# A change to a kernel

A Trainium2 kernel in raw Bass. Each change is traced through the code before it is run; then its result is given, and at the end why.

## The inputs

From the reference program:

~~~python
D_MODEL = 1024
BATCH = 1
SEQ = 1024
DEPTH = 1
DEC_BATCH = 8
DEC_SEQ = 8
PAST_LEN = 2048
PAGE_SIZE = 128
N_Q_HEADS = 8
N_KV_HEADS = 2
HEAD_DIM = 64
WINDOW = 128
ATTN_BLOCK = 128
N_MLSTM_HEADS = 4
MLSTM_HEAD_DIM = 128
MLSTM_CHUNK = 64
N_GROUPS = 4
EXPERTS_PER_GROUP = 8
N_EXPERTS = N_GROUPS * EXPERTS_PER_GROUP
TOP_K = 2
D_EXPERT = 512
MOE_BLOCK = 128
EPS = 1e-6
NEG_INF = -1e30
ATTN_Q_W = N_Q_HEADS * HEAD_DIM
ATTN_KV_W = N_KV_HEADS * HEAD_DIM
MLSTM_W = N_MLSTM_HEADS * MLSTM_HEAD_DIM
SPLITS = [ATTN_Q_W, ATTN_KV_W, ATTN_KV_W, MLSTM_W, MLSTM_W, MLSTM_W, MLSTM_W, N_MLSTM_HEADS, N_MLSTM_HEADS, D_MODEL, D_MODEL]
D_IN_PROJ = sum(SPLITS)
kernel_name = "hybrid_swa_mlstm_hmoe_step"
_drawn_inputs = setup_inputs
def setup_inputs(seed: int = 0) -> dict:
    key = jax.random.key(seed)
    ks = jax.random.split(key, 32)
    f32 = jnp.float32
    L = DEPTH
    H, dm = N_MLSTM_HEADS, MLSTM_HEAD_DIM
    w_buf = min(WINDOW, PAST_LEN)
    def nrm(k, shape, scale):
        return jax.random.normal(k, shape, f32) * scale
    return {
        "x_prompt": nrm(ks[0], (BATCH, SEQ, D_MODEL), 1.0),
        "x_sample": nrm(ks[1], (DEC_BATCH, DEC_SEQ, D_MODEL), 1.0),
        "cache_k": nrm(ks[2], (L, DEC_BATCH, w_buf, N_KV_HEADS, HEAD_DIM), 1.0),
        "cache_v": nrm(ks[3], (L, DEC_BATCH, w_buf, N_KV_HEADS, HEAD_DIM), 1.0),
        "state_C": nrm(ks[4], (L, DEC_BATCH, H, dm, dm), 0.1),
        "state_n": nrm(ks[5], (L, DEC_BATCH, H, dm), 0.1),
        "state_m": nrm(ks[6], (L, DEC_BATCH, H), 1.0),
        "attn_norm_w": 1.0 + nrm(ks[7], (L, D_MODEL), 0.02),
        "w_in": nrm(ks[8], (L, D_MODEL, D_IN_PROJ), D_MODEL ** -0.5),
        "q_norm_w": 1.0 + nrm(ks[9], (L, HEAD_DIM), 0.02),
        "k_norm_w": 1.0 + nrm(ks[10], (L, HEAD_DIM), 0.02),
        "attn_sinks": nrm(ks[11], (L, N_Q_HEADS), 0.5),
        "mlstm_i_bias": nrm(ks[12], (L, H), 0.1),
        "mlstm_f_bias": jnp.linspace(3.0, 6.0, H, dtype=f32)[None] + nrm(ks[13], (L, H), 0.1),
        "mlstm_norm_w": 1.0 + nrm(ks[14], (L, MLSTM_W), 0.02),
        "w_proj_attn": nrm(ks[15], (L, ATTN_Q_W, D_MODEL), ATTN_Q_W ** -0.5),
        "w_proj_mlstm": nrm(ks[16], (L, MLSTM_W, D_MODEL), MLSTM_W ** -0.5),
        "w_out": nrm(ks[17], (L, D_MODEL, D_MODEL), D_MODEL ** -0.5),
        "ffn_norm_w": 1.0 + nrm(ks[18], (L, D_MODEL), 0.02),
        "w_router_group": nrm(ks[19], (L, D_MODEL, N_GROUPS), D_MODEL ** -0.5),
        "b_router_group": nrm(ks[20], (L, N_GROUPS), 0.01),
        "w_router_expert": nrm(ks[21], (L, D_MODEL, N_EXPERTS), D_MODEL ** -0.5),
        "b_router_expert": nrm(ks[22], (L, N_EXPERTS), 0.01),
        "w_gate_e": nrm(ks[23], (L, N_EXPERTS, D_MODEL, D_EXPERT), D_MODEL ** -0.5),
        "w_up_e": nrm(ks[24], (L, N_EXPERTS, D_MODEL, D_EXPERT), D_MODEL ** -0.5),
        "w_down_e": nrm(ks[25], (L, N_EXPERTS, D_EXPERT, D_MODEL), D_EXPERT ** -0.5),
    }
def setup_inputs(seed=0):
    import zlib
    import numpy as np
    out = dict(_drawn_inputs(seed))
    spreads = {}
    factors = {'b_router_expert': 2.808}
    for name, (base, spread) in spreads.items():
        noise = np.random.default_rng([zlib.crc32(name.encode()), seed]).standard_normal(out[name].shape)
        drawn = base * np.exp(spread * noise) if base else spread * noise
        out[name] = jnp.asarray(drawn.astype(out[name].dtype))
    for name, factor in factors.items():
        out[name] = (out[name] * factor).astype(out[name].dtype)
    return out
~~~

## The kernel

This version passes the check below. Parts that the changes do not touch are left out, as marked.

~~~python
from contextlib import ExitStack, contextmanager
from dataclasses import dataclass
from typing import Callable
import concourse.bass as bass
import numpy as np
from concourse import mybir
F32 = mybir.dt.float32
F32R = mybir.dt.float32r
I32 = mybir.dt.int32
BF16 = mybir.dt.bfloat16
U32 = mybir.dt.uint32
ALU = mybir.AluOpType
ACT = mybir.ActivationFunctionType
AX = mybir.AxisListType
P = 128
D = 1024
KD = D // P
TP = 1024
TS = 64
SB, ST = 8, 8
T = TP + TS
# ... lines 22 to 41 left out
MAXB = NE + (2 * T) // SLOTS
# ... lines 43 to 54 left out
    def __init__(self, eng, sem, base=0):
        self.eng, self.sem, self.base, self.n = eng, sem, base, 0
# ... lines 57 to 66 left out
    def sem(name):
        made.append(nc.alloc_semaphore(name=name))
        return made[-1]
# ... lines 70 to 78 left out
def project(nc, a, S):
    with ExitStack() as ctx:
        sem = ctx.enter_context(stage_semaphores(nc, S["left"]))
# ... lines 82 to 85 left out
        w_ring, w_hi, w_lo = ([sb(f"{n}0", [P, KD, width[0]], dt), nc.alloc_sbuf_tensor_at(f"{n}1", [P, KD, CW], dt, offset=room + i * ring)]
# ... lines 87 to 92 left out
        side = [nc.alloc_sbuf_tensor_at("f_side0", [P, KD - 1, P], F32R, offset=nc.sbuf_base - 4 * (3 * D - 2 * T)),
                nc.alloc_sbuf_tensor_at("f_side1", [P, 1, P], F32R, offset=S["mixed_at"] + 4 * (2 * half + 2 * T))]
        junk = early[:, 0:D]
        f_tile = [early[:, (1 + u) * D:(2 + u) * D].rearrange("p (k t) -> p k t", k=KD) for u in range(2)]
        r_f, r_x = (S["mixed"][0:H, 2 * half + i * T:2 * half + (i + 1) * T] for i in range(2))
        r_m, r_b = (early[0:H, i * T:(i + 1) * T] for i in range(2))
        r_i, gates = sb("row_i", [H, T]), sb("gate_rows", [P, T])
        if_tok = nc.alloc_sbuf_tensor_at("if_tok", [P, NT + 1, 64], F32, offset=room + 3 * ring)
# ... lines 101 to 134 left out
        seqs = lambda ap: ap[:, TP:T].rearrange("h (c t) -> h c t", t=ST)
# ... lines 136 to 138 left out
        with nc.Block() as block:
# ... lines 140 to 173 left out
            def _(sp):
# ... lines 175 to 177 left out
                def store(n):
# ... lines 179 to 182 left out
                    sp.dma_start(a["proj"][TP:T, columns(n, CW)], stage[v][:TS, NT, :]).then_inc(stored[v], 16)
# ... lines 184 to 319 left out
            def _(dve):
# ... lines 321 to 349 left out
                first = lambda ap: ap[:, TP:T:ST]
# ... lines 351 to 372 left out
                def difference_rows():
# ... lines 374 to 376 left out
                    for dst, src in ((m_last, r_m), (b_last, r_b)):
                        rows.link(dve.tensor_copy(dst[:, 0:8], src[:, P - 1:TP:P]))
                        rows.link(dve.tensor_copy(dst[:, 8:16], src[:, TP + ST - 1:T:ST]))
# ... lines 380 to 433 left out
            def _(pe):
                pe.wait_ge(ms_ready, 6)
                def product(cc, v, t, w=CW):
                    b, r = 3 * v + t % 3, tile_rows(t)
                    pe.wait_ge(free[b], 3 * cc + t // 3 + 1)
                    if t == NT:
                        for k in range(KD):
                            if k:
                                pe.matmul(banks[b][:r, :w], f_hi[:, k, TP:T], w_lo[v][:, k, 0:w], start=False, stop=False)
                            ins = pe.matmul(banks[b][:, :w], f_side(slice(k, k + 1)).rearrange("p o t -> p (o t)"), w_hi[v][:, k, 0:w], start=(k == 0), stop=(k == KD - 1))
                            if k == 0:
                                pe.matmul(banks[b][:r, :w], f_hi[:, k, TP:T], w_lo[v][:, k, 0:w], start=False, stop=False)
# ... lines 446 to 528 left out
def mix_prompt(nc, a, S):
    with ExitStack() as ctx:
        sem = ctx.enter_context(stage_semaphores(nc, S["left"]))
        sb = lambda n, s, dt=F32: ctx.enter_context(nc.sbuf_tensor(n, s, dt))
        ps = lambda n, c: ctx.enter_context(nc.psum_tensor(n, [P, c], F32))
        GB, XA, XB, XC = S["gate_banks"], ps("xa", 1024), ps("xb", 1024), ps("xc", 512)
        sb("gate_weights", [P, 4 * KD * P])
        used = S["room_at"]
        def place(name, shape):
            nonlocal used
            used += 4 * int(np.prod(shape[1:]))
            return nc.alloc_sbuf_tensor_at(name, shape, F32, offset=used - 4 * int(np.prod(shape[1:])))
# ... lines 541 to 558 left out
        e_sb = [sb(f"gate{c}", [P, n]) for c, (_, n) in enumerate(GCH)]
# ... lines 560 to 588 left out
        with nc.Block() as block:
            @block.sync
            def _(sp):
# ... lines 592 to 619 left out
                def ahead():
                    sp.dma_start(a["k_prompt"][0, 0].rearrange("t h d -> t (h d)"), kn[:]).then_inc(s["outs"], 16)
                    sp.dma_start(a["v_prompt"][0, 0].rearrange("t h d -> t (h d)"), vs[1][:]).then_inc(s["outs"], 16)
                    for m, (o, n) in enumerate(MERGE_COLS):
                        for i in range(2):
                            sp.dma_start(S["gate"][m][:, i, 0:n], a["gates"][KD * i, :, o:o + n]).then_inc(S["gate_loaded"][m], 16)
# ... lines 626 to 656 left out
            def _(act):
# ... lines 658 to 663 left out
                def gate(t, step):
# ... lines 665 to 678 left out
                def tile(t, u, tt, next_head):
# ... lines 680 to 687 left out
                    gate(t, 0)
# ... lines 689 to 698 left out
                    gate(t, 1)
                    gate(t, 2)
# ... lines 701 to 703 left out
                    gate(t, 3)
# ... lines 705 to 716 left out
                    gate(t, 4)
# ... lines 718 to 730 left out
                    gate(t, 5)
# ... lines 732 to 847 left out
            def _(pe):
# ... lines 849 to 864 left out
                def gate(t, step, halfway=None):
# ... lines 866 to 878 left out
                def tile(t, u, tt, _):
# ... lines 880 to 888 left out
                    gate(t, 0)
# ... lines 890 to 910 left out
                    gate(t, 1)
                    gate(t, 2)
# ... lines 913 to 920 left out
                    gate(t, 3)
# ... lines 922 to 926 left out
                    gate(t, 4)
# ... lines 928 to 944 left out
                    gate(t, 5, turn_n if at(t, NT - 1) else None)
                tiles(pe, tile)
def sample_and_merge(nc, a, S, R):
    NK = WIN + TS
    with ExitStack() as ctx:
        sem = ctx.enter_context(stage_semaphores(nc))
        sb = lambda n, s, dt=F32: ctx.enter_context(nc.sbuf_tensor("s_" + n, s, dt))
        ps = lambda n, c: ctx.enter_context(nc.psum_tensor("s_" + n, [P, c], F32))
        at = lambda n, s, dt, o: nc.alloc_sbuf_tensor_at(n, s, dt, offset=o)
        XG, XA, XB, XC, AB, MB = ps("xg", 1024), ps("xa", 1024), ps("xb", 512), ps("xc", 512), ps("attn_bank", 512), ps("mlstm_bank", 512)
        pt = sb("proj_tile", [TS, CTOK])
        base = S["f_lo_at"]
        Cs = at("s_C_states", [P, SB, H, NL], F32, base)
        kc, vc = (at(f"s_cache_{n}", [P, SB, P], F32, base + 4 * SB * (H * NL + i * P)) for i, n in enumerate("kv"))
        qm = at("s_mq_seq", [P, H, SB, TS], F32, base + 4 * SB * (H * NL + 2 * P))
        cb = at("s_c_rows", [TS, H, TS], F32, base + 4 * SB * (H * NL + 2 * P + H * TS))
        kcT = sb("cache_kT", [P, SB, P])
        sq, qn, kn = sb("qk_square", [TS, CV]), sb("q_normed", [TS, G, P]), sb("k_normed", [TS, P])
        ssq, rs = sb("qk_ssq", [TS, HQ + HKV]), sb("qk_rs", [TS, HQ + HKV])
        qT, mqT, mkT, knT = sb("qT", [P, SB, G, ST]), sb("mqT", [P, H, TS]), sb("mkT", [P, H, TS]), sb("knT", [P, TS])
        gcol = S["gcol"][:, NT * 16:(NT + 1) * 16]
        gi, p_i, cols = sb("row_ids", [P, 4], I32), sb("partition_id", [P, 1], I32), sb("row_cols", [P, 4])
        g_hot, sink4 = sb("g_one_hot", [P, G]), sb("sink_pick", [P, HKV, G])
        slope, sinkc = sb("slope", [P, HKV]), sb("sink_col", [P, HKV])
        late = sb("late_room", [P, 9 * P + 8 * NK])
        late_at = nc.sbuf_base - 4 * (9 * P + 8 * NK)
        dist, dist_i, bad = (at("s_" + n, [P, 3, P], dt, late_at + 4 * 3 * P * i) for i, (n, dt) in enumerate((("dist", F32), ("dist_i", I32), ("invalid", F32))))
        bias, s_sb = (at("s_" + n, [P, 4, NK], F32, late_at + 4 * (9 * P + 4 * NK * i)) for i, n in enumerate(("bias", "scores")))
        n_rows = sb("n_rows", [SB * H, DM])
        mx, nmx, dsink, den, esink = (sb(n, [P, 4]) for n in ("mx", "nmx", "dsink", "den", "esink"))
        pTc, pTn, o_sb = sb("cache_probsT", [P, 4, P]), sb("new_probsT", [TS, 4, P]), sb("attn", [P, 4, DH])
        arg, sw = sb("decay", [TS, H, TS]), sb("weighted_scores", [TS, H, TS])
        V1, hn = sb("V1", [TS, H, NL]), sb("h_num", [TS, H, NL])
        wvm = [sb(f"wv_seq{u}", [TS, H, NL]) for u in range(2)] + [at("s_wv_seq2", [TS, H, NL], F32, late_at + 4 * 2 * KD * P), hn]
        win_m, seq_hot = sb("w_in_seq", [TS, SB, H]), sb("seq_one_hot", [TS, SB])
        hh, sq2, eo = sb("h", [TS, H, DM]), qn, sb("e_mo", [TS, H, DM])
        d4, ss2, rs2 = sb("den_mlstm", [TS, H]), sb("h_ssq", [TS, H]), sb("h_rs", [TS, H])
        TILE = 4 * KD * P
        w_raw = [S["w_proj0"]["raw"], S["w_ring1_raw"]]
        w_lo, w_hi = ([S["w_proj0"][n], at(f"g_w_{n}1", [P, KD, P], dt, S["room_at"] + TILE * (2 + i))]
                      for i, n, dt in ((0, "lo", F32R), (1, "hi", F32R)))
        for ring, i, n, dt in ((w_raw, 0, "w_raw", F32), (w_lo, 0, "w_lo", F32R), (w_hi, 1, "w_hi", F32R)):
            ring.append(at(f"g_{n}2", [P, KD, P], dt, late_at + TILE * i))
        def slot(n):
            return n % 2 if n < KD else (0, 2, 1)[(n - KD) % 3]
        def loads_until(n):
            return sum(slot(i) == slot(n) for i in range(1, n + 1))
        merged0 = R.merged0
        mixed, x_lo, x_hi = S["mixed"][:].rearrange("p (k t) -> p k t", k=KD), S["x_lo"], S["x_hi"]
        PARTS = [(4 * i, o, n) for o, n in ((0, 2 * P), (2 * P, 3 * P), (5 * P, 3 * P), (TP, TS)) for i in range(2)]
        FIRST_UNITS, UNITS = 2 * KD, 3 * KD
        def unit(m):
            if m < FIRST_UNITS:
                f, s = divmod(m, 2)
# ... lines 999 to 1004 stand in the diff
            ss2_ready rs2_ready wv_ready st_upd C_done oT_full attnT_ready hh_ready hT_full hT_ready m0_hi_ready early_hi_ready
            x_hi_ready x_lo_ready w_hi_ready w_lo_ready a_full a_taken m_full m_taken gate_own merged""".split()
        s = {n: sem("ms_" + n) for n in names}
        w_loaded, e_loaded = S["w_proj_loaded"], S["gate_loaded"]
        kview = lambda name: a[name][0].rearrange("b k h d -> k b (h d)")
        two = lambda ap: ap.rearrange("p (h e) -> p h e", h=2)
        def update_banks(b):
            return (XA[:, 0:2 * NL], XA[:, 512:512 + 2 * NL]) if b % 2 == 0 else (XB[:, 0:2 * NL], XG[:, 512:512 + 2 * NL])
        with nc.Block() as block:
            @block.sync
            def _(sp):
                def load_w(n):
                    cols = slice(n % KD * P, (n % KD + 1) * P)
                    for dst, view in proj_parts(a, w_raw[slot(n)]):
                        sp.dma_start(dst, view[:, :, cols]).then_inc(w_loaded[slot(n)], 16)
                def load_gates(m):
                    f, _, o, n, _ = unit(m)
                    for i in range(2):
                        sp.dma_start(gate[m % 3][:, i, 0:n], a["gates"][f + KD * i, :, o:o + n]).then_inc(e_loaded[m % 3], 16)
                def again(m):
                    sp.wait_ge(s["m_full"], m + 1)
                    if m >= FIRST_UNITS:
                        if m < UNITS - 3:
                            load_w(unit(m)[1] + 3)
                    elif m % 2:
                        load_w(KD + 2 if m == FIRST_UNITS - 1 else m // 2 + 2)
                    if m < UNITS - 3:
                        sp.wait_ge(s["merged"], m + 1)
                        load_gates(m + 3)
                def states_out(b):
                    sp.wait_ge(s["C_done"], b + 1)
                    sp.dma_start(a["C_sample"][0, b].rearrange("h d e -> d h e"), Cs[:, b, :, 0:DM]).then_inc(s["outs"], 16)
                def load_out(k):
                    sp.dma_start(R.w_out[:, k, :], a["w_out"][0].rearrange("(k p) c -> p k c", p=P)[:, k, :]).then_inc(R.w_out_loaded[k], 16)
                sp.dma_start(pt[:], a["proj"][TP:T, :]).then_inc(s["pt_loaded"], 16)
                for c in range(3):
                    sp.wait_ge(S["gates_stored"][c], 16 * 2 * NT)
                load_gates(2)
                sp.dma_start(kc[:], kview("cache_k")).then_inc(s["kc_loaded"], 16)
                sp.dma_start(n_rows[:], a["state_n"][0].rearrange("b h d -> (b h) d")).then_inc(s["n_loaded"], 16)
                sp.dma_start(cb[:], a["row_c"][:, TP:T].unsqueeze(0).broadcast_to([TS, H, TS])).then_inc(s["cb_loaded"], 16)
                for m in range(4):
# ... lines 1047 to 1073 left out
                for m in range(FIRST_UNITS + 1, UNITS - 3):
# ... lines 1075 to 1150 left out
                act.copy(pTc[:].rearrange("p c q -> p (c q)"), XA[:, 0:512]).then_inc(s["pTc_ready"], 1)
                w_split(4)
                weighted(2)
                x_split(5)
                act.wait_ge(s["hh0_ready"], 1)
                act.activation(sq2[:], hh[:], ACT.Square, scale=DM ** -0.5).then_inc(s["sq2_ready"], 1)
                weighted(3)
                w_split(5)
                w_split(6)
                weighted(4)
                weighted(5)
                w_split(7)
                weighted(6)
                weighted(7)
                x_split(6)
                w_split(8)
                x_split(7)
                act.wait_ge(s["n_turned"], 1)
                act.copy(n_rows[:], XC[0:SB * H, 256:256 + DM]).then_inc(s["n_out_ready"], 1)
                for n in range(9, 2 * KD):
                    w_split(n)
                    if n == 12:
                        act.wait_ge(s["outs"], 16 * (3 + 3 * SB))
                        act.wait_ge(s["merged"], FIRST_UNITS)
                        act.copy(R.m0_hi[:], merged0[:, 0, :, :]).then_inc(s["m0_hi_ready"], 1)
                    if n > 12:
                        k = EARLY_K[n - 13]
                        act.wait_ge(R.w_out_loaded[k], 16)
                        act.copy(R.w_out_hi[:, k, :], R.w_out[:, k, :]).then_inc(s["early_hi_ready"], 1)
            @block.vector
            def _(dve):
                own = Own(dve, s["dve_own"])
                L = own.link
                def x_split(i):
                    k, o, n = PARTS[i]
                    dve.wait_ge(s["x_hi_ready"], i - 3)
                    dve.tensor_tensor(x_lo[:, k:k + 4, o:o + n], mixed[:, k:k + 4, o:o + n], x_hi[:, k:k + 4, o:o + n].bitcast(F32), ALU.subtract).then_inc(s["x_lo_ready"], 1)
                def w_split(n):
                    dve.wait_ge(s["w_hi_ready"], n)
                    dve.tensor_tensor(w_lo[slot(n)][:], w_raw[slot(n)][:], w_hi[slot(n)][:].bitcast(F32), ALU.subtract).then_inc(s["w_lo_ready"], 1)
                def join(m):
                    f, _, o, n, _ = unit(m)
                    g = gate[m % 3]
# ... lines 1194 to 1199 stand in the diff
                    if m < FIRST_UNITS:
                        by_tile = lambda ap: ap.rearrange("p (t c) -> p t c", c=P)
                        dst, x, y = merged0[:, o // P:(o + n) // P, f, :], by_tile(g[:, 0, 0:n]), by_tile(g[:, 1, 0:n])
                    else:
                        dst, x, y = S["featT"][:, f, 0:n], g[:, 0, 0:n], g[:, 1, 0:n]
                    dve.tensor_tensor(dst, x, y, ALU.add).then_inc(s["merged"], 1)
                dve.wait_ge(s["numbers_ready"], 1)
                for c, (shift, mask) in enumerate(((0, ST - 1), (3, G - 1), (5, 3))):
                    L(dve.tensor_scalar(gi[:, c:c + 1], p_i[:], shift, mask, ALU.logical_shift_right, ALU.bitwise_and))
                L(dve.tensor_copy(cols[:, 0:3], gi[:, 0:3]))
                L(dve.scalar_tensor_tensor(cols[:, 3:4], cols[:, 2:3], float(ST), cols[:, 0:1], ALU.mult, ALU.add))
                for g in range(G):
                    L(dve.tensor_scalar(g_hot[:, g:g + 1], cols[:, 1:2], float(g), None, ALU.is_equal))
                L(dve.tensor_scalar(slope[:, 0:1], g_hot[:, 0:1], -0.5, None, ALU.mult))
                for g in range(1, G):
                    L(dve.scalar_tensor_tensor(slope[:, 0:1], g_hot[:, g:g + 1], -2.0 ** -(g + 1), slope[:, 0:1], ALU.mult, ALU.add))
                L(dve.tensor_scalar(slope[:, 1:2], slope[:, 0:1], 2.0 ** -G, None, ALU.mult))
                join(0)
                w_split(1)
                join(1)
                dve.wait_ge(s["sq_ready"], 1)
                dve.reduce_sum(ssq[:], sq[:].rearrange("p (h d) -> p h d", d=DH), axis=AX.X).then_inc(s["ssq_ready"], 1)
                dve.wait_ge(s["ids_ready"], 1)
                L(dve.tensor_tensor(win_m[:], bc(gcol[:TS, 12:12 + H], 1, SB), bc(seq_hot[:], 2, H), ALU.mult))
                dve.sem_inc(s["win_ready"], 1)
                L(dve.tensor_tensor(sink4[:], S["sink"][:].rearrange("p (v g) -> p v g", g=G), bc(g_hot[:], 1, HKV), ALU.mult))
                L(dve.reduce_sum(sinkc[:], sink4[:], axis=AX.X))
                join(2)
                dve.wait_ge(s["rs_ready"], 1)
                L(dve.tensor_tensor(qn[:].rearrange("p g (v d) -> p v g d", v=HKV), pt[:, CQ:CK].rearrange("p (v g d) -> p v g d", v=HKV, g=G),
                                    bc(rs[:, 0:HQ].rearrange("p (v g) -> p v g", g=G), 3, DH), ALU.mult))
                L(dve.tensor_tensor(kn[:].rearrange("p (v d) -> p v d", v=HKV), pt[:, CK:CV].rearrange("p (v d) -> p v d", v=HKV),
                                    bc(rs[:, HQ:HQ + HKV], 2, DH), ALU.mult))
                dve.tensor_tensor(kn[:], kn[:], S["kw"][:TS].rearrange("p v d -> p (v d)"), ALU.mult).then_inc(s["qkn_ready"], 1)
                dve.wait_ge(s["mT_full"], 1)
                dve.wait_ge(s["ACT_T_ready"], 1)
                dve.tensor_copy(mkT[:], XB[:, 256:512].rearrange("p (h t) -> p h t", h=H)).then_inc(s["DVE_T_ready"], 1)
                dve.wait_ge(s["nT_full"], 1)
                dve.tensor_copy(Cs[:, :, :, DM], XC[:, 256:256 + SB * H].rearrange("p (b h) -> p b h", h=H)).then_inc(s["n_ready"], 1)
                for b in range(SB):
                    ins = dve.tensor_copy(qm[:, :, b, b * ST:(b + 1) * ST], mqT[:, :, b * ST:(b + 1) * ST])
                ins.then_inc(s["qm_ready"], 1)
# ... lines 1242 to 1341 left out
                dve.tensor_tensor(S["hT"][:, :, TP:T], XC[:, 0:256].rearrange("p (h t) -> p h t", h=H), bc(S["mnw"][:], 2, TS), ALU.mult).then_inc(s["hT_ready"], 1)
# ... lines 1343 to 1350 left out
                for m in range(FIRST_UNITS, UNITS):
# ... lines 1352 to 1355 left out
                    if m == UNITS - 5:
                        dve.wait_ge(s["m0_hi_ready"], 1)
                        dve.tensor_tensor(R.m0_lo[:], merged0[:, 0, :, :], R.m0_hi[:].bitcast(F32), ALU.subtract)
                    elif UNITS - 5 < m < UNITS - 1:
                        i = m - (UNITS - 4)
# ... lines 1361 to 1364 left out
            def _(pe):
                I = S["ident"]
                halves = [slice(0, DH), slice(DH, P)]
                def merge(m):
# ... lines 1369 to 1371 left out
                    for i, (bank, name) in enumerate(((AB, "a"), (MB, "m"))):
# ... lines 1373 to 1487 left out
                for m in range(FIRST_UNITS, UNITS):
# ... lines 1489 to 1496 left out
class Room:
    def __init__(self, nc, at, size):
        self.nc, self.at, self.end = nc, at, at + size
    def place(self, name, shape, dt=F32, size=4):
# ... lines 1501 to 1503 left out
        return self.nc.alloc_sbuf_tensor_at(name, shape, dt, offset=at)
def route(nc, a, S, R, room, banks, sem, first_gate_hi):
    sb = lambda n, s, dt=F32: room.place("r_" + n, s, dt)
    Y, (XT, LG, RK) = banks[0:2], banks[2:]
    m_at = room.at
    w_out, w_r = R.w_out, nc.alloc_sbuf_tensor_at("w_router", [P, KD, NG + NE], F32, offset=R.spare_at)
    m_both, xh_both = sb("merged", [P, 4 * KD * P]), sb("xh", [P, 2 * D])
    m_hi, m_lo = ([nc.alloc_sbuf_tensor_at(f"r_merged_{n}{u}", [P, KD, P], F32R, offset=m_at + 4 * KD * P * (2 * i + u)) for u in range(2)]
                  for i, n in enumerate(("hi", "lo")))
    w_hi, w_lo = R.w_out_hi, R.w_out_lo
    assert m_at + 16 * KD * P == R.w_hi_at + 4 * KD * D + 16 * KD * P
    free = lambda i: S["featT"][:, :, (3 + i) * P + TS:(4 + i) * P + TS]
    square_out, xhT, ffn_w = (free(i) for i in range(3))
    down1 = R.w_out[:, KD // 2:KD, :].rearrange("p k d -> p (k d)")
    junk = down1[:, 2 * KD * P:3 * KD * P]
    xh = [xh_both[:, u * D:(u + 1) * D] for u in range(2)]
    by_k = lambda ap: ap.rearrange("p (k t) -> p k t", k=KD)
    bias = sb("b_router", [P, NG + NE])
    ssq, rs = sb("ssq", [P, 1]), sb("rs", [P, 1])
    rev, iota_i = sb("falling", [P, NE]), sb("iota_i", [P, P], I32)
    lg, ge, gs = sb("lg", [P, NG + NE]), sb("g_exp", [P, NG]), sb("g_sum", [P, 1])
    m1, m2, ng, dm, gh = (sb(n, [P, 1]) for n in ("m1", "m2", "neg_gmax", "m2_m1", "pick"))
    ghot, em, sc = sb("g_hot", [P, NG]), sb("e_masked", [P, NE]), sb("scored", [P, NE])
    hot = sb("expert_hot", [P, 2, NT + 1, NE])
    both, before = sb("both", [P, NT + 1, NE]), sb("before", [P, NT + 2, NE])
    upper = nc.alloc_sbuf_tensor_at("upper", [P, P], F32, offset=R.spare_at + 4 * KD * (NG + NE))
    cnt, nb, incl, start, home = (sb(n, [P, NE]) for n in ("count", "n_extra", "incl", "extra_row", "home_row"))
    NX = -(-T // SLOTS) - 1
    limits = sb("block_limits", [P, NX])
    NR, MAIN = NT + 1, NT - 1
    pick = junk[:, 0:2 * NR * NE].rearrange("p (j t e) -> p j t e", j=2, e=NE)
    rank, home_row, extra, dest = (sb(n, [P, 2 * NR]) for n in ("rank", "home_of", "extra_of", "dest_f"))
    by_choice = lambda ap: ap[:].rearrange("p (j t) -> p j t", j=2)
    hot_tok = sb("hot_token", [P, 2, NR, NE])
    lg2, ge2 = sb("lg_pair", [P, 2, NG + NE]), sb("g_exp_pair", [P, 2, NG])
    p1, p2, png, pdm, pgs, pgh, pw = (sb("pair_" + n, [P, 2]) for n in ("m1", "m2", "neg_gmax", "m2_m1", "g_sum", "pick", "sum"))
    pghot, pem, psc = sb("pair_g_hot", [P, 2, NG]), sb("pair_masked", [P, 2, NE]), sb("pair_scored", [P, 2, NE])
    tok = sb("token_ids", [P, NT + 1])
    row = sb("iota_row", [P, P])
    s_hot = down1[:, 0:2 * (NT + 1) * SLOTS].rearrange("p (i s) -> p i s", s=SLOTS)
    over = junk[:, 0:NE * NX].rearrange("p (e k) -> p e k", k=NX)
    x_loaded = [sem(f"r_x_loaded{t}") for t in range(NT + 1)]
    names = """small_loaded m_hi_ready m_ready w_hi_ready w_lo_ready y_full x2_ready ssq_ready rs_ready pool_own dve_own dve_once xh_ready
# ... lines 1547 to 1552 stand in the diff
    def choices_in_order(dve):
        own = Own(dve, order_own)
        L = own.link
        low_row, high_row, swap = rank[:, 0:NR], rank[:, NR:], extra[:, 0:NR]
        w, moved = [R.weight[:, :, j] for j in range(2)], [home_row[:, j * NR:(j + 1) * NR] for j in range(2)]
        dve.wait_ge(R.numbers_ready, 1)
        dve.tensor_tensor(low_row, dest[:, 0:NR], dest[:, NR:], ALU.min)
        dve.tensor_tensor(high_row, dest[:, 0:NR], dest[:, NR:], ALU.max)
        L(dve.tensor_tensor(swap, dest[:, 0:NR], dest[:, NR:], ALU.is_gt))
        dve.tensor_tensor(moved[0], w[0], swap, ALU.mult)
        L(dve.tensor_tensor(moved[1], w[1], swap, ALU.mult))
        dve.tensor_tensor(w[0], w[0], moved[0], ALU.subtract)
        L(dve.tensor_tensor(w[1], w[1], moved[1], ALU.subtract))
        dve.tensor_tensor(w[0], w[0], moved[1], ALU.add)
        dve.tensor_tensor(w[1], w[1], moved[0], ALU.add)
        first_of_last, to_end, late = gs[:], m1[:], home_row[:, 0:NR]
        L(dve.tensor_scalar(to_end, incl[:, NE - 1:NE], NE - 1.5, 0.5, ALU.add, ALU.mult))
        L(dve.tensor_scalar(to_end, to_end, 1.5 * 2.0 ** 23, None, ALU.add))
        L(dve.tensor_scalar(to_end, to_end, -1.5 * 2.0 ** 23, None, ALU.add))
        L(dve.tensor_scalar(first_of_last, to_end, 2.0 * SLOTS, float(SLOTS), ALU.mult, ALU.add))
        L(dve.tensor_scalar(to_end, first_of_last, -1.0, float(MAXB * SLOTS), ALU.mult, ALU.add))
        L(dve.tensor_scalar(late, high_row, first_of_last, to_end, ALU.is_ge, ALU.mult))
        L(dve.tensor_tensor(high_row, high_row, late, ALU.add))
        dve.tensor_copy(R.row_of, rank[:]).then_inc(R.ordered, 1)
    R.choices_in_order = choices_in_order
    stored = [sem(f"r_stored{u}") for u in range(2)]
    perm = "(p k) c -> p k c"
    def merged(t, r):
        if t < 5:
            return R.merged0[:, t, :, 0:r]
        return S["featT"][:, :, (t - 5) * P:(t - 5) * P + r]
    def tiles(eng, body):
        with eng.Fori(0, NT // 2) as tt:
            for u in range(2):
                body(2 * tt + u, u, tt, P)
        body(NT, 0, NT // 2, TS)
    def on_sync(sp):
        sp.sem_inc(s["xn_stored"], 2)
        for dst, src in ((w_r[:, :, 0:NG], a["w_router_group"][0].rearrange(perm, p=P)),
                         (w_r[:, :, NG:NG + NE], a["w_router_expert"][0].rearrange(perm, p=P)),
                         (bias[:, 0:NG], a["b_router_group"].broadcast_to([P, NG])),
                         (bias[:, NG:NG + NE], a["b_router_expert"].broadcast_to([P, NE])),
                         (ffn_w, by_k(a["ffn_norm_w"].broadcast_to([P, D])))):
            sp.dma_start(dst, src).then_inc(s["small_loaded"], 16)
        def load_x(t):
            src = a["x_sample"].rearrange("b t d -> (b t) d") if t == NT else a["x_prompt"][0, t * P:(t + 1) * P, :]
            sp.dma_start(R.x2[:tile_rows(t), t, :], src).then_inc(x_loaded[t], 16)
        for t in range(4):
            load_x(t)
        load_expert(sp, a, R, 0, 0, (0, 1))
        for t in range(NT + 1):
            u, r = t % 2, tile_rows(t)
            if t + 4 <= NT:
                sp.wait_ge(s["m_ready"], t + 1)
                load_x(t + 4)
            sp.wait_ge(s["xh_ready"], t + 1)
            sp.dma_start(a["xh2"][t * P:t * P + r, :], xh[u][:r]).then_inc(stored[u], 16)
            sp.wait_ge(stored[u], 16 * (t // 2) + 16)
            sp.sem_inc(s["xn_stored"], 1)
        sp.wait_ge(s["y_full"], NT + 1)
        load_expert(sp, a, R, 1, 1, (0,))
        load_expert(sp, a, R, 0, 0, (2,))
        sp.wait_ge(R.xb_loaded[0], 16)
        load_expert(sp, a, R, 1, 1, (1,))
        sp.wait_ge(R.rows_known, 1)
# ... lines 1618 to 1623 stand in the diff
        pool.memset(R.token_of[:, MAXB:MAXB + 2], 0)
        pool.memset(before[:, 0, :], 0.0)
        c.link(pool.memset(upper[:], 1.0))
        c.link(pool.affine_select(out=upper[:], in_=upper[:], pattern=[[1, P]], compare_op=ALU.is_gt, fill=0.0, base=0, channel_multiplier=-1))
        c.link(pool.iota(iota_i[:], pattern=[[-1, P]], base=NE, channel_multiplier=0))
        c.link(pool.tensor_copy(rev[:], iota_i[:, 0:NE]))
        c.link(pool.iota(iota_i[:], pattern=[[1, P]], base=0, channel_multiplier=0))
        c.link(pool.tensor_copy(row[:], iota_i[:]))
        c.link(pool.iota(iota_i[:, 0:NE], pattern=[[SLOTS, NE]], base=0, channel_multiplier=0))
        c.link(pool.tensor_copy(home[:], iota_i[:, 0:NE]))
        c.link(pool.iota(iota_i[:, 0:NX], pattern=[[SLOTS, NX]], base=SLOTS, channel_multiplier=0))
        c.link(pool.tensor_copy(limits[:], iota_i[:, 0:NX]))
        c.link(pool.iota(iota_i[:, 0:NT + 1], pattern=[[P, NT + 1]], base=0, channel_multiplier=1))
        c.link(pool.tensor_copy(tok[:], iota_i[:, 0:NT + 1]))
        c.link(pool.affine_select(out=tok[:, NT:NT + 1], in_=tok[:, NT:NT + 1], pattern=[[0, 1]], compare_op=ALU.is_ge,
                                  fill=0.0, base=TS - 1, channel_multiplier=-1))
        def body(t, u, tt, r):
            pool.wait_ge(s["ssq_ready"], t + 1)
            pool.tensor_tensor(ssq[:r], ssq[:r], S["eps"][:r, 0:1], ALU.add).then_inc(s["pool_own"], 1)
            pool.wait_ge(s["pool_own"], t + 1)
            pool.tensor_tensor(rs[:r], ssq[:r], S["minus_half"][:r, 0:1], ALU.pow).then_inc(s["rs_ready"], 1)
        tiles(pool, body)
        pool.wait_ge(s["home_ready"], 1)
        pool.wait_ge(s["xn_stored"], NT + 3)
        for u in range(2):
            pool.tensor_copy(R.idx[u][:], R.token_of[:, u:u + 1]).then_inc(s["idx_ready"], 1)
        for u in range(2):
            pool.wait_ge(s["idx_ready"], u + 1)
            pool.indirect_dma_start(R.xb[u][:], None, a["xh2"], bass.IndirectOffsetOnAxis(ap=R.idx[u][:, 0:1], axis=0)).then_inc(R.xb_loaded[u], 16)
    def on_scalar(act):
        def stationary(t):
            r = tile_rows(t)
            if t >= 2:
                act.wait_ge(s["y_full"], t - 1)
            act.copy(m_hi[t % 2][:, :, 0:r], merged(t, r)).then_inc(s["m_hi_ready"], 1)
        def square(t):
            r = tile_rows(t)
            act.wait_ge(s["x2_ready"], t + 1)
            act.activation(square_out[:r], by_k(R.x2[:r, t, :]), ACT.Square, scale=float(D) ** -0.5, accum_out=ssq[:r]).then_inc(s["ssq_ready"], 1)
        def exps(t, r):
            act.wait_ge(s["ng_ready"], t + 1)
            act.activation(ge[:r], lg[:r, 0:NG], ACT.Exp, bias=ng[:r], accum_out=gs[:r]).then_inc(s["gexp_ready"], 1)
# ... lines 1666 to 1685 left out
    def on_vector(dve):
# ... lines 1687 to 1702 left out
            dve.wait_ge(s["xn_stored"], t + 1)
            dve.scalar_tensor_tensor(by_k(xh[u][:r]), by_k(x2), rs[:r, 0:1], ffn_w[:r], ALU.mult, ALU.mult).then_inc(s["xh_ready"], 1)
        def turned(t, u, r):
            dve.wait_ge(s["xt_full"], t + 1)
            dve.tensor_copy(xhT[:, :, 0:r], XT[:, :].rearrange("p (k t) -> p k t", k=KD)[:, :, 0:r]).then_inc(s["xhT_ready"], 1)
        def choose(t, r):
            own = Own(dve, s["dve_own"], t * K)
            L = own.link
            at = lambda ap: row_of(ap, t, r)
            dve.wait_ge(s["lg_full"], t + 1)
            L(dve.tensor_tensor(lg[:r], LG[:r, 0:NG + NE], bias[:r], ALU.add))
            g, e3 = lg[:r, 0:NG], lg[:r, NG:].rearrange("p (g e) -> p g e", g=NG)
            L(dve.reduce_max(m1[:r], g, axis=AX.X))
            dve.tensor_scalar(ng[:r], m1[:r], -1.0, None, ALU.mult).then_inc(s["ng_ready"], 1)
            L(dve.tensor_scalar(ghot[:r], g, m1[:r, 0:1], None, ALU.is_equal))
            L(dve.tensor_tensor(ghot[:r], ghot[:r], rev[:r, 0:NG], ALU.mult))
            L(dve.reduce_max(gh[:r], ghot[:r], axis=AX.X))
            L(dve.tensor_scalar(ghot[:r], ghot[:r], gh[:r, 0:1], None, ALU.is_equal))
            L(dve.tensor_scalar(ghot[:r], ghot[:r], 1.0, -NEG, ALU.subtract, ALU.mult))
            L(dve.tensor_tensor(em[:r].rearrange("p (g e) -> p g e", g=NG), e3, bc(ghot[:r], 2, EPG), ALU.add))
            for j, m in enumerate((m1, m2)):
                h = at(hot[:, j])
                L(dve.reduce_max(m[:r], em[:r], axis=AX.X))
                L(dve.scalar_tensor_tensor(sc[:r], em[:r], m[:r, 0:1], rev[:r], ALU.is_equal, ALU.mult))
                L(dve.reduce_max(gh[:r], sc[:r], axis=AX.X))
                L(dve.tensor_scalar(h, sc[:r], gh[:r, 0:1], None, ALU.is_equal))
                if j == 0:
                    L(dve.scalar_tensor_tensor(em[:r], h, 2 * NEG, em[:r], ALU.mult, ALU.add))
            dve.tensor_tensor(dm[:r], m2[:r], m1[:r], ALU.subtract).then_inc(s["dm_ready"], 1)
            L(dve.tensor_tensor(at(both), at(hot[:, 0]), at(hot[:, 1]), ALU.add))
            nxt = before[:, NT + 1] if r == TS else before[:, bass.ds(t + 1, 1)].rearrange("p o e -> p (o e)")
            cur = before[:, NT] if r == TS else before[:, bass.ds(t, 1)].rearrange("p o e -> p (o e)")
            bth = both[:, NT] if r == TS else both[:, bass.ds(t, 1)].rearrange("p o e -> p (o e)")
            L(dve.tensor_tensor(nxt, cur, bth, ALU.add))
            w1, w2 = (R.weight[:r, NT, j:j + 1] if r == TS else R.weight[:r, bass.ds(t, 1), j:j + 1].rearrange("p o e -> p (o e)") for j in range(2))
            dve.wait_ge(s["d_exp_ready"], t + 1)
            L(dve.scalar_tensor_tensor(m1[:r], dm[:r], 1.0, gs[:r], ALU.add, ALU.mult))
            L(dve.reciprocal(w1, m1[:r]))
            L(dve.tensor_tensor(w2, w1, dm[:r], ALU.mult))
            dve.sem_inc(s["tile_done"], 1)
            assert own.n == K, own.n
        def step(t, u, r):
# ... lines 1745 to 1751 stand in the diff
        stationary(1)
        dve.wait_ge(s["small_loaded"], 16 * 5)
        dve.wait_ge(s["consts"], 13)
        residual(0, 0, P)
        turned(0, 0, P)
        for t in range(1, NT):
            step(t, t % 2, P)
        once = Own(dve, s["dve_once"])
        L = once.link
        def ranks(banks, t0, nt):
            counted = banks[:, 0:nt * NE].rearrange("p (t e) -> p t e", e=NE)
            for j in range(2):
                L(dve.tensor_tensor(pick[:, j, t0:t0 + nt], counted, hot[:, j, t0:t0 + nt], ALU.mult))
            L(dve.reduce_sum(by_choice(rank)[:, :, t0:t0 + nt], pick[:, :, t0:t0 + nt], axis=AX.X))
        def one_hots(t0, nt):
            for j in range(2):
                ins = dve.tensor_tensor(s_hot[:, j * NR + t0:j * NR + t0 + nt], bc(by_choice(rank)[:, j, t0:t0 + nt], 2, SLOTS),
                                        bc(row[:, 0:SLOTS], 1, nt), ALU.is_equal)
                L(ins)
            dve.sem_inc(s["s_hot_ready"], 1)
        def tokens(t0, nt):
            for j in range(2):
                L(dve.tensor_tensor(hot_tok[:, j, t0:t0 + nt], hot[:, j, t0:t0 + nt], bc(tok[:, t0:t0 + nt], 2, NE), ALU.mult))
        def looked_up(dst, rows, t0, nt):
            for j in range(2):
                L(dve.tensor_tensor(pick[:, j, t0:t0 + nt], bc(rows[:], 1, nt), hot[:, j, t0:t0 + nt], ALU.mult))
            L(dve.reduce_sum(by_choice(dst)[:, :, t0:t0 + nt], pick[:, :, t0:t0 + nt], axis=AX.X))
        def first_ranks():
            looked_up(home_row, home, 0, MAIN)
            dve.wait_ge(s["ranks_full"], 1)
            ranks(RK, 0, MAIN)
        residual(NT, 0, TS, first_ranks)
        tokens(0, MAIN)
        turned(NT, 0, TS)
        one_hots(0, MAIN)
        dve.wait_ge(s["lg_full"], NR)
        L(dve.tensor_tensor(lg2[:, 0], LG[:, 0:NG + NE], bias[:], ALU.add))
        L(dve.tensor_tensor(lg2[:TS, 1], LG[:TS, 64:64 + NG + NE], bias[:TS], ALU.add))
        g, e3 = lg2[:, :, 0:NG], lg2[:, :, NG:].rearrange("p t (g e) -> p t g e", g=NG)
        L(dve.reduce_max(p1[:], g, axis=AX.X))
        dve.tensor_scalar(png[:], p1[:], -1.0, None, ALU.mult).then_inc(s["ng_ready"], 1)
        L(dve.tensor_tensor(pghot[:], g, bc(p1[:], 2, NG), ALU.is_equal))
# ... lines 1794 to 1841 left out
    def on_tensor(pe):
# ... lines 1843 to 1898 left out
        R.spare_products = spare_products
        pe.wait_ge(s["tile_done"], MAIN)
        count(RK, 0, MAIN).then_inc(s["ranks_full"], 1)
# ... lines 1902 to 1919 left out
def load_expert(sp, a, R, e, u, parts=(0, 1, 2)):
# ... lines 1921 to 1923 left out
def experts(nc, a, S, R, room, banks, sem):
# ... lines 1925 to 1931 left out
    def place(name, shape, dt=F32):
        nonlocal used
        used += 4 * int(np.prod(shape[1:]))
        assert used <= 4 * KD * T
        return nc.alloc_sbuf_tensor_at("e_" + name, shape, dt, offset=S["featT_at"] + used - 4 * int(np.prod(shape[1:])))
# ... lines 1937 to 1940 left out
    low = [[nc.alloc_sbuf_tensor_at(f"e_w_lo{u}{i}", [P, PIECE * 2], F32R, offset=R.w_at[u][i]) for i in range(3)] for u in range(2)]
    NR, NX = NT + 1, MAXB - NE
    def spare(name, shape, dt, size):
        nonlocal used
        used += size * int(np.prod(shape[1:]))
        assert used <= 4 * KD * T and used % 4 == 0
        return nc.alloc_sbuf_tensor_at("e_" + name, shape, dt, offset=S["featT_at"] + used - size * int(np.prod(shape[1:])))
# ... lines 1948 to 1953 left out
    iota_i = nc.alloc_sbuf_tensor_at("e_iota_i", [P, SLOTS], I32, offset=at)
    cmp = nc.alloc_sbuf_tensor_at("e_compared", [1, NX, NE], BF16, offset=at)
    bx = nc.alloc_sbuf_tensor_at("e_block_expert_f", [1, NX], F32, offset=at + 2 * NX * NE)
    dest_f = nc.alloc_sbuf_tensor_at("e_dest_f", [P, 2 * NR], F32, offset=b_tok_at)
    label = nc.alloc_sbuf_tensor_at("e_token_label", [SLOTS, 2 * NX], F32, offset=b_tok_at)
# ... lines 1959 to 1962 left out
    R.numbers_ready = s["numbers_ready"]
    rows_loaded = [[sem(f"e_rows_loaded{n}{t}") for t in range(NR)] for n in range(2)]
    first_added, second_added, y_stored = sem("e_first_added"), sem("e_second_added"), sem("e_y_stored")
    wide = [[nc.alloc_sbuf_tensor_at(f"rows{u}{i}", [P, 4, D], F32, offset=R.w_at[u][i]) for i in range(2)] for u in range(2)]
    rows = [[wide[n][t // 4][:, t % 4, :] for t in range(NT)] + [xb[1 - n][:TS, :]] for n in range(2)]
    hi_ready, lo_ready, done = ([sem(f"e_{n}_{i}") for i in ("gate", "up", "down")] for n in ("w_hi_ready", "w_lo_ready", "done"))
# ... lines 1969 to 2066 left out
    R.first_hi, R.first_hi_ready = hi(GATE, 0, 0), hi_ready[GATE]
# ... lines 2068 to 2097 left out
        def step(b, u, tt, before, end=False):
# ... lines 2099 to 2294 left out
        sem = ctx.enter_context(stage_semaphores(nc))
# ... lines 2296 to 2329 left out
SCRATCH = [("proj", (T, CTOK)), ("gates", (NGT, P, T)), ("xh2", (T, D)), ("expert_rows", ((MAXB + 1) * SLOTS, D)),
           ("row_c", (H, T))]
class Routing:
    pass
def build(nc, a):
    def alloc(ctx, name, shape, dt=F32):
        return ctx.enter_context(nc.sbuf_tensor(name, shape, dt))
    def placed(ctx, name, shape):
        tensor = alloc(ctx, name, shape)
        return tensor, nc.sbuf_base - 4 * int(np.prod(shape[1:]))
    with ExitStack() as ctx:
        ctx.enter_context(nc.allow_non_contiguous_dma(reason="small vectors and edge columns"))
        S = {"ident": alloc(ctx, "ident", [P, P]), "ones": alloc(ctx, "ones", [P, P]),
             "minus_half": alloc(ctx, "minus_half", [P, 16]), "eps": alloc(ctx, "eps", [P, 16]),
             "placed": placed, "left": []}
        S["featT"], S["featT_at"] = placed(ctx, "featT", [P, KD, T])
        f_lo, f_lo_at = placed(ctx, "f_lo_room", [P, KD * T])
        S["f_lo_at"] = f_lo_at
        S["f_hi"], S["f_lo"] = (nc.alloc_sbuf_tensor_at(n, [P, KD, T], F32R, offset=at) for n, at in (("f_hi", S["featT_at"]), ("f_lo", f_lo_at)))
        S["attn_nw"] = alloc(ctx, "attn_nw", [P, KD])
        mixed, mixed_at = placed(ctx, "mixed", [P, KD * T])
        S["mixed"], S["mixed_at"] = mixed, mixed_at
        S["x_hi"], S["x_lo"] = (nc.alloc_sbuf_tensor_at(f"mixed_{n}", [P, KD, T], F32R, offset=at) for n, at in (("hi", S["featT_at"]), ("lo", mixed_at)))
        S["w_proj0"] = {}
        R = Routing()
        R.x2, S["room_at"] = placed(ctx, "x2", [P, NT + 1, D])
        for i, n, dt in ((0, "raw", F32), (0, "lo", F32R), (1, "hi", F32R)):
            S["w_proj0"][n] = nc.alloc_sbuf_tensor_at(f"w_proj0_{n}", [P, KD, P], dt, offset=S["room_at"] + 4 * KD * P * i)
        S["first_proj_tile"] = nc.alloc_sbuf_tensor_at("first_proj_tile", [P, CTOK], F32, offset=S["room_at"])
        R.merged0 = nc.alloc_sbuf_tensor_at("merged0", [P, 5, KD, P], F32, offset=S["room_at"] + 16 * D)
        R.w_out = nc.alloc_sbuf_tensor_at("w_out", [P, KD, D], F32, offset=f_lo_at)
        R.spare_at = f_lo_at + 4 * KD * D
        R.w_out_loaded = [nc.alloc_semaphore(name=f"w_out_loaded{k}") for k in range(KD)]
        for i, name in enumerate(("attnT", "hT")):
            S[name] = mixed[:, 4 * i * T:4 * (i + 1) * T].rearrange("p (k t) -> p k t", k=4)
        with ExitStack() as mixers:
# ... lines 2366 to 2369 left out
            at, tile = nc.sbuf_base, 4 * KD * P
            for i, (name, dt) in enumerate((("wg", F32), ("wg_lo", F32R), ("wg_hi", F32R))):
                S[name] = [nc.alloc_sbuf_tensor_at(f"{name}{j}", [P, KD, P], dt, offset=at + tile * (2 * (i == 2) + j)) for j in range(2)]
            width = T - 5 * P
            S["gate"] = [nc.alloc_sbuf_tensor_at(f"g_gate{u}", [P, 2, width], F32, offset=S["bias_at"] + 8 * width * u) for u in range(2)]
            S["w_ring1_raw"] = nc.alloc_sbuf_tensor_at("g_w_raw1", [P, KD, P], F32, offset=S["room_at"] + 2 * tile)
            S["proj_stored"] = nc.alloc_semaphore(name="proj_stored1")
            S["gates_stored"] = [nc.alloc_semaphore(name=f"gates_stored{c}") for c in range(3)]
            S["gate_loaded"], S["w_proj_loaded"] = ([nc.alloc_semaphore(name=f"{n}_loaded{u}") for u in range(3)] for n in ("gate", "w_proj"))
# ... lines 2379 to 2382 left out
            R.w_out_hi, R.w_out_lo = (nc.alloc_sbuf_tensor_at(f"w_out_{n}", [P, KD, D], F32R, offset=o) for n, o in (("hi", R.w_hi_at), ("lo", f_lo_at)))
            at = R.w_hi_at + 4 * KD * D + 16 * KD * P
            R.m0_hi, R.m0_lo = (nc.alloc_sbuf_tensor_at(f"first_merged_{n}", [P, KD, P], F32R, offset=at + 4 * KD * P * i) for i, n in ((1, "hi"), (0, "lo")))
            sample_and_merge(nc, a, S, R)
        R.weight = alloc(ctx, "token_weights", [P, NT + 1, 2])
        R.dest = alloc(ctx, "token_rows", [P, 2 * (NT + 1)], I32)
        R.token_of = alloc(ctx, "token_of_slot", [SLOTS, MAXB + 2], I32)
        R.block_expert = alloc(ctx, "block_expert", [1, MAXB - NE + AHEAD], I32)
        R.last_block = alloc(ctx, "last_block", [1, 1], I32)
        R.incl = alloc(ctx, "extra_blocks_before", [1, NE])
        R.idx = [alloc(ctx, f"idx{u}", [SLOTS, 1], U32) for u in range(2)]
        R.xb = [nc.alloc_sbuf_tensor_at(f"x_rows{u}", [SLOTS, D], F32, offset=S["featT_at"] + 4 * D * u) for u in range(2)]
        R.xb_loaded = [nc.alloc_semaphore(name=f"x_rows_loaded{u}") for u in range(2)]
# ... lines 2396 to 2399 left out
        R.w = [[mixed[:, i * half:(i + 1) * half].rearrange("p (k c) -> p k c", k=KD) for i in range(2)],
               [w_gate, w_up]]
        R.w_at = [[mixed_at, mixed_at + 4 * half, w_out_at], [gate_at, up_at, w_out_at + 4 * half]]
        for u in range(2):
            R.w[u].append(R.w_out[:, u * KD // 2:(u + 1) * KD // 2, :])
        R.w_loaded = [[[nc.alloc_semaphore(name=f"w_loaded{u}{i}{j}") for j in range(2)] for i in range(3)] for u in range(2)]
# ... lines 2406 to 2421 left out
~~~

## The check

Each version is built for the chip and then run in the instruction-level simulator with its race detector on. The run must end, and the outputs must be finite and agree with the reference within bounds. A version can fail by a data race, a semaphore race, a deadlock, NaN or inf, wrong values, a read of memory that it has not written, or a refusal by the build. The simulator fills memory that was never written with NaN and refuses most reads of bytes that still belong to an earlier tile.

## Change 1, to the kernel above

~~~diff
--- before.py
+++ after.py
@@ -999,6 +999,7 @@
                 return f, f, (0, 2 * P)[s], (2 * P, 3 * P)[s], (1, 3)[s]
             return m - FIRST_UNITS, m - FIRST_UNITS + KD, 5 * P, T - 5 * P, 7
         gate = S["gate"] + [sb("gate2", [P, 2, T - 5 * P])]
+        R.last_gate = nc.alloc_sbuf_tensor_at("last_gate", [P, 2, T - 5 * P], F32, offset=nc.sbuf_base - 8 * (T - 5 * P))
         names = """pt_loaded cb_loaded kc_loaded vc_loaded C_loaded n_loaded nT_full n_ready n_turned n_out_ready outs pool_own dve_own numbers_ready ids_ready sq_ready ssq_ready rs_ready qkn_ready V1_ready mT_full qkT_full kcT_full kcT_ready
             ACT_T_ready DVE_T_ready sc_full st_full nmx_ready p_ready arg_ready W_ready SW_ready
             pT_full pTc_ready pTn_ready o_full osb_ready hn_full qm_ready eo_ready hh0_ready sq2_ready win_ready
@@ -1194,6 +1195,8 @@
                     dve.wait_ge(e_loaded[m % 3], 32 * (m // 3) + 32)
                     dve.wait_ge(s["a_full"], m + 1)
                     dve.tensor_tensor(g[:, 0, 0:n], AB[:, 0:n], g[:, 0, 0:n], ALU.mult).then_inc(s["a_taken"], 1)
+                    if m == UNITS - 1:
+                        return
                     dve.wait_ge(s["m_full"], m + 1)
                     dve.tensor_tensor(g[:, 1, 0:n], MB[:, 0:n], g[:, 1, 0:n], ALU.mult).then_inc(s["m_taken"], 1)
                     dve.wait_ge(s["m_taken"], m + 1)
@@ -1547,6 +1550,7 @@
         xt_full xhT_ready lg_full ng_ready gexp_ready dm_ready d_exp_ready tile_done ranks_full s_hot_ready
         pair_done counts_full home_full home_ready idx_ready consts xn_stored""".split()
     s = {n: sem("r_" + n) for n in names}
+    last_scaled, last_joined = sem("r_last_scaled"), sem("r_last_joined")
     R.y_full, R.rows_known, R.last_known = s["y_full"], sem("r_rows_known"), sem("r_last_known")
     R.ordered, order_own = sem("r_ordered"), sem("r_order_own")
     R.row_of = R.dest[:].bitcast(U32)
@@ -1618,6 +1622,7 @@
         load_expert(sp, a, R, 1, 1, (2,))
     def on_gpsimd(pool):
         c = Own(pool, s["consts"])
+        pool.wait_ge(last_joined, 1)
         pool.memset(lg2[:], 0.0)
         for i in range(AHEAD):
             pool.memset(R.block_expert[:, i:i + 1], NE - AHEAD + i)
@@ -1745,7 +1750,14 @@
             residual(t, u, r)
             choose(t - 1, P)
             turned(t, u, r)
+        def last_join():
+            g, n = R.last_gate, T - 5 * P
+            dve.tensor_tensor(g[:, 1, 0:n], RK[:, 0:n], g[:, 1, 0:n], ALU.mult).then_inc(last_scaled, 1)
+            dve.wait_ge(last_scaled, 1)
+            dve.tensor_tensor(S["featT"][:, KD - 1, 0:n], g[:, 0, 0:n], g[:, 1, 0:n], ALU.add).then_inc(last_joined, 1)
+            dve.wait_ge(last_joined, 1)
         dve.sem_inc(s["m_ready"], 1)
+        last_join()
         for i, k in enumerate(LATE_K):
             dve.wait_ge(s["w_hi_ready"], i + 1)
             dve.tensor_tensor(w_lo[:, k, :], w_out[:, k, :], w_hi[:, k, :].bitcast(F32), ALU.subtract).then_inc(s["w_lo_ready"], 1)
~~~

### Trace

1. The hunks in order.
- Hunk 1 adds `R.last_gate`, an alias of shape [P, 2, 448] placed at `nc.sbuf_base - 8 * (T - 5 * P)`, right after `gate2` is allocated.
- Hunk 2 makes `join(m)` return after the `a_taken` multiply when `m == UNITS - 1`. It touches `MB`, `gate[m % 3]`, `m_full`, `m_taken`, `merged` and `featT`.
- Hunk 3 adds the semaphores `last_scaled` and `last_joined`.
- Hunk 4 puts `pool.wait_ge(last_joined, 1)` at the head of `on_gpsimd`.
- Hunk 5 adds `last_join` on VectorE in `route`. It reads `RK[:, 0:448]` and `last_gate`, and writes `last_gate[:, 1]` and `featT[:, 7, 0:448]`. It is called after `dve.sem_inc(s["m_ready"], 1)`.

2. Does the alias cover the right buffer? T = 1088, so T - 5P = 448, and [P, 2, 448] fp32 is 3584 bytes = 8 × 448. The offset follows the `placed` pattern, `nc.sbuf_base - 4 * prod(shape[1:])`, so it covers `gate2` exactly. UNITS = 24, m = 23, 23 % 3 = 2, so `gate[2]` is `gate2`. `unit(23)` gives f = 7, o = 640, n = 448, and the old destination was `featT[:, 7, 0:448]`, which is what `last_join` writes. Indices agree.

3. Are the dropped increments awaited? `m_taken` and `merged` now end at 23 instead of 24. `again(m)` waits on `merged >= m + 1` only for m < 21, at most 21. ScalarE waits on `merged >= 16`. The skipped `m_full >= 24` wait ordered the read of `MB` after TensorE's last group; the new read comes in a later block. The waits in `merge` and the tail of the vector loop are left out. For m = 23 `merge` can only need the earlier units' `m_taken`, up to 23. No printed wait needs 24.

4. Is `RK` the bank that was `MB`? In `sample_and_merge` the order is XG (2 banks), XA (2), XB, XC, AB, MB, so `MB` is the eighth bank. In `route`, `Y, (XT, LG, RK) = banks[0:2], banks[2:]`. `XT` is viewed as k = 8 tiles of up to 128 columns, so it is 1024 fp32, 2 banks, and `LG` and `RK` come last. If each `Y` is 1024 wide, the total is 4 + 2 + 1 + 1 = 8 and `RK` is the eighth bank. The allocation lines (2296 to 2329) are left out.

5. Who writes `RK[:, 0:448]` under that name before `last_join` reads it? Nobody. The matmuls of unit 23 wrote those bytes as `s_mlstm_bank`, a `psum_tensor` released when the `ExitStack` of `sample_and_merge` closes. The first printed write to `RK` is `count(RK, 0, MAIN)`, after `tile_done >= 7`. So the first read of `RK` meets bytes that still belong to the earlier tensor, which the simulator refuses.

6. The same question for `last_gate`. `load_gates(23)` writes `gate[2]`, and `join(23)` writes `g[:, 0]`, both under the name `s_gate2`, released at the same point. Nothing writes `last_gate[:, 1]` before `dve.tensor_tensor(g[:, 1, 0:n], RK[:, 0:n], g[:, 1, 0:n], ALU.mult)` reads it. The kernel's aliases such as `x_lo` over `mixed` or `m0_hi` are written under their own name before being read. `f_hi` and `x_hi` sit over a live `featT`. Here nothing has been written under the new name, so this operand is a second case of the same fault in the same instruction.

7. Is the instruction legal? It has one PSUM input and one SBUF input. The Trainium skill, PSUM — Partial Sum Buffer, allows VectorE at most one tensor input from PSUM, which holds. The add has two SBUF inputs both starting at partition 0. The build has no printed reason to refuse.

8. Ordering inside `last_join`. The read-after-write on `g[:, 1]` is closed by `dve.wait_ge(last_scaled, 1)`. VectorE's later reads of `featT` follow `dve.wait_ge(last_joined, 1)`. ScalarE's `stationary(5)` reads `featT[:, :, 0:128]` after `y_full >= 4`, which needs VectorE's `w_lo_ready` increments issued after that wait. TensorE's write of `RK` follows `tile_done`, later in the vector stream.

9. Can `route`'s buffers overwrite `gate2` first? GpSimd's memsets are held by `pool.wait_ge(last_joined, 1)`. The sync queue's `bias` load and ScalarE's `m_hi` copies carry no such wait. Whether `room` overlaps `gate2` for them depends on lines left out, so a race there is possible but not shown.

10. Deadlock? `last_join` waits only on its own two increments, so GpSimd is released, and `consts >= 13` is reached later.

11. Weighing. Steps 5 and 6 show a read, on every schedule, of PSUM and SBUF bytes never written under the new names and last owned by released tensors. It is the first new instruction in `route`'s vector stream. The race of step 9 is only possible. The forecast is a refused read of an earlier tile's bytes at the first multiply of `last_join`.

Verdict before the run: it reads memory that it has not written, or goes out of bounds (chance of passing: 27 in 100).

### Result

The version read memory that it had not written, or went out of bounds.

~~~text
RuntimeError: Attempt to read data for psum tensor ranks_gate (id: 20) accessed memory that's potentially conflicting with
  - s_mlstm_bank (line 952, 
~~~

## Trying a fix

Step 5 found this: ranks_gate (id 20) is the reading tensor, evidently `RK`, and s_mlstm_bank, whose line 952 heads the cut conflict list, is `MB`. Step 6 names the same slip on `last_gate`. Each read needs the handle its bytes were written through.

~~~diff
--- before.py
+++ after.py
@@ -999,6 +999,8 @@
                 return f, f, (0, 2 * P)[s], (2 * P, 3 * P)[s], (1, 3)[s]
             return m - FIRST_UNITS, m - FIRST_UNITS + KD, 5 * P, T - 5 * P, 7
-        gate = S["gate"] + [sb("gate2", [P, 2, T - 5 * P])]
+        sb("gate2", [P, 2, T - 5 * P])
         R.last_gate = nc.alloc_sbuf_tensor_at("last_gate", [P, 2, T - 5 * P], F32, offset=nc.sbuf_base - 8 * (T - 5 * P))
+        gate = S["gate"] + [R.last_gate]
+        R.last_product = MB
         names = """pt_loaded cb_loaded kc_loaded vc_loaded C_loaded n_loaded nT_full n_ready n_turned n_out_ready outs pool_own dve_own numbers_ready ids_ready sq_ready ssq_ready rs_ready qkn_ready V1_ready mT_full qkT_full kcT_full kcT_ready
             ACT_T_ready DVE_T_ready sc_full st_full nmx_ready p_ready arg_ready W_ready SW_ready
@@ -1753,5 +1755,5 @@
         def last_join():
             g, n = R.last_gate, T - 5 * P
-            dve.tensor_tensor(g[:, 1, 0:n], RK[:, 0:n], g[:, 1, 0:n], ALU.mult).then_inc(last_scaled, 1)
+            dve.tensor_tensor(g[:, 1, 0:n], R.last_product[:, 0:n], g[:, 1, 0:n], ALU.mult).then_inc(last_scaled, 1)
             dve.wait_ge(last_scaled, 1)
             dve.tensor_tensor(S["featT"][:, KD - 1, 0:n], g[:, 0, 0:n], g[:, 1, 0:n], ALU.add).then_inc(last_joined, 1)
~~~

The loads and the first multiply now write `last_gate` under its own name, and the product is read as `s_mlstm_bank`, the name TensorE wrote. No space or count changes. Two risks remain: the handle `MB` is used after its context closed, which could be refused, and the race of step 9 may have been hidden by the first fault. Neither is shown by a printed line, so a pass is more likely than not. Chance of passing: 66 in 100.

The patched version passed the check.

The run confirms that `route` may read the last product through `MB`'s own handle after its scope closes. It does not show that the `last_gate` hunk was needed, since no run tested it alone, and the patched version was not run on a chip. If `RK` was the same bank, addresses and order stay as they were, so the patch only quiets the check. It gives up no overlap and no part of the change.

## Why change 1 failed

The rule comes from the check as stated: most reads are refused while their bytes still belong to an earlier tensor. A tensor at the same address under a new name owns those bytes only after a write of its own.

Before the change two things protected these lines. `join(23)` read `MB` through its own handle, inside the scope of `sample_and_merge`. In `route`, `ranks` read `RK` only after `ranks_full`, that is after `count(RK, 0, MAIN)` had written it.

The Trainium skill, PSUM — Partial Sum Buffer, says PSUM data persists until overwritten, so on this read likely only the checker objects; not run on a chip.

The trace in hindsight. Step 5 decided it. Step 4 rested on left-out allocation lines and an assumed width for `Y`; the message confirms that the bank read overlaps the earlier one. Step 3 rested on the unprinted waits of `merge`; the patched version keeps that hunk and ends, so no wait needs 24. Step 6's second case, the `last_gate` alias, was not reported; in the patched version the loads and the first multiply write through that alias too, and no run shows the old form alone. Step 9's doubt, an overwrite of `gate2` by the `bias` load or `m_hi` copies, raised no race in the patched version's simulation.

To carry over. When the last consumer of a PSUM or SBUF buffer is moved into a later stage, check under which tensor name the bytes were last written, and read them through that handle rather than through a new tensor at the same address that has not yet written them.
